# A change to a kernel

A Trainium2 kernel in raw Bass. Each change is traced through the code before it is run; then its result is given, and at the end why.

## The inputs

From the reference program:

~~~python
D_MODEL = 1024
BATCH = 1
SEQ = 256
DEPTH = 2
GRID_W = 64
CTX_LEN = 256
HEAD_DIM = 64
MLA_HEADS = D_MODEL // (2 * HEAD_DIM)
MLA_Q_RANK = 3 * D_MODEL // 8
MLA_KV_RANK = D_MODEL // 4
MLA_NOPE = HEAD_DIM
MLA_ROPE = HEAD_DIM // 2
MLA_QK = MLA_NOPE + MLA_ROPE
MLA_V = HEAD_DIM
NA_HEADS = D_MODEL // (2 * HEAD_DIM)
NA_WIN_ROWS = 8
NA_WIN_COLS = 16
D_IN = MLA_Q_RANK + MLA_KV_RANK + MLA_ROPE + 3 * NA_HEADS * HEAD_DIM
ROPE_THETA = 10000.0
Q_BLOCK = 128
CONV_WIDTH = 31
PEER_HEADS = 8
PEER_N_KEYS = 128
PEER_N_EXPERTS = PEER_N_KEYS * PEER_N_KEYS
PEER_TOPK = 16
PEER_KEY_DIM = 256
PEER_TOKEN_BLOCK = 128
EPS = 1e-6
CHUNK = 64
RMS_EPS = 1e-6
D_FF = 2816
DA_HEADS = 4
DA_HEAD_DIM = 64
DA_V_DIM = 2 * DA_HEAD_DIM
DA_WIDTH = DA_HEADS * DA_V_DIM
ML_HEADS = 4
ML_QK_DIM = 64
ML_V_DIM = 128
ML_WIDTH = ML_HEADS * ML_V_DIM
ML_CONV = 4
ML_QK_COLS = 2 * ML_HEADS * ML_QK_DIM
MIX_WIDTH = DA_WIDTH + ML_WIDTH
SPLIT_IDX = tuple(int(s) for s in np.cumsum(COLS)[:-1])
def setup_inputs(seed=0):
    out = dict(first_inputs(seed))
    for name, value in second_inputs(seed + 1).items():
        if name != "x":
            out[name + "_2"] = value
    return out
def setup_inputs(seed=0):
    import zlib
    import numpy as np
    out = dict(_drawn_inputs(seed))
    spreads = {}
    factors = {'g_norm1': 2.741,
     'mla_g_qa': 8.0,
     'mla_g_kva': 4.627,
     'mla_g_q': 8.0,
     'mla_g_k': 8.0,
     'na_g_q': 8.0,
     'na_g_k': 8.0,
     'na_rpb': 6.724,
     'conv_b_pw1': 18.234,
     'conv_b_ln': 8.297,
     'ml_conv_b_2': 7.95,
     'g_norm2': 3.027,
     'conv_b_dw': 8.0,
     'conv_g_ln': 2.979,
     'conv_b_pw2': 3.104}
    for name, (base, spread) in spreads.items():
        noise = np.random.default_rng([zlib.crc32(name.encode()), seed]).standard_normal(out[name].shape)
        drawn = base * np.exp(spread * noise) if base else spread * noise
        out[name] = jnp.asarray(drawn.astype(out[name].dtype))
    for name, factor in factors.items():
        out[name] = (out[name] * factor).astype(out[name].dtype)
    return out
~~~

## The kernel

This version passes the check below. Parts that the changes do not touch are left out, as marked.

~~~python
import itertools
import math
from collections import namedtuple
from contextlib import ExitStack
import numpy as np
import concourse.bass as bass
from concourse import mybir
F32 = mybir.dt.float32
F32R = mybir.dt.float32r
U32 = mybir.dt.uint32
ALU = mybir.AluOpType
ACT = mybir.ActivationFunctionType
AX_X = mybir.AxisListType.X
P = 128
D = 1024
KC = D // P
T = 256
TB = T // P
# ... lines 19 to 27 left out
FF_TILES = 2816 // P
# ... lines 29 to 39 left out
SLOTS = 4
HALF = D // 2
# ... lines 42 to 48 left out
PICKS = H * TB * TOPK
# ... lines 50 to 91 left out
PHASES = [("ada", 0), ("attn", 0), ("peer", 0), ("conv", 0), ("peer", 1)]
for _l in range(LAYERS):
    PHASES += [("ffn", 2 * _l), ("mix", _l), ("ffn", 2 * _l + 1)]
BLOCKS = [ph for ph in PHASES if ph[0] in ("ffn", "mix")]
Use = namedtuple("Use", "unit first per")
Product = namedtuple("Product", "bank use per on_tile unit ready ready_per")
class Plan:
# ... lines 99 to 126 left out
    def products(self, period, times=1, tiles=None):
# ... lines 128 to 184 left out
        before, plan.bank_set = plan.bank_set, banks
# ... lines 186 to 302 left out
def bass_two_blocks(nc, stream, mod_rows_in, c_rows, x_cols, ctx_cols, cols_in, const_in, tab_attn, tab_mix, rpb_windows, keys_in, gain_rows,
# ... lines 304 to 307 left out
    with ExitStack() as ctx:
        def sb(name, shape, dt=F32):
            return ctx.enter_context(nc.sbuf_tensor(name, shape, dt))
        def sem(name):
            return ctx.enter_context(nc.semaphore(name))
        weights = sb("weights", [P, SLOTS, D])
# ... lines 314 to 331 left out
        ps = ctx.enter_context(nc.psum_tensor("ps", [P, 8, 512], F32))
        h_tok = h_res[:, :, :].rearrange("p c t -> p (c t)").rearrange("p (b n) -> p b n", b=TB)
        x_tok = sq[:, :].rearrange("p (b n) -> p b n", b=TB)
        row_root = sb("row_root", [P, 4, TB])
# ... lines 336 to 340 left out
        def y_tok(b):
            return ps[:, 2 * b:2 * b + 2, :].rearrange("p b n -> p (b n)")
# ... lines 343 to 410 left out
        V = carve([("diags", EARLY_TAPS * P), ("pad", KC * PAD), ("acc", KC * T), ("sg", 4 * T), ("tmp", 2 * T), ("rows", 3 * D)])
# ... lines 412 to 417 left out
        M = carve([("z", 16 * T), ("vd", TB * 512), ("vl", TB * 512), ("tab", 6 * T), ("rt", 2 * 2 * T),
# ... lines 419 to 421 left out
        z = M["z"].rearrange("p (c t) -> p c t", c=16)
        vd = M["vd"].rearrange("p (b n) -> p b n", b=TB)
        vl = M["vl"].rearrange("p (b n) -> p b n", b=TB)
        cos_d, sin_d = M["tab"][:, 0:T], M["tab"][:, T:2 * T]
        da_mask = M["tab"][:, 2 * T:4 * T].rearrange("p (b k) -> p b k", b=TB)
        causal = M["tab"][:, 4 * T:6 * T].rearrange("p (b k) -> p b k", b=TB)
        da_rt = M["rt"].rearrange("p (b c t) -> p b c t", b=2, c=2)
        da_sh = M["sh"].rearrange("p (b c t) -> p b c t", b=AHEAD, c=2)
        da_pr = M["pr"].rearrange("p (b c t) -> p b c t", b=AHEAD, c=2)
# ... lines 431 to 436 stand in the diff
        u_t = M["ut"].rearrange("p (b h) -> p b h", b=TB)
        ml_arg = M["arg"].rearrange("p (b s t) -> p b s t", b=2, s=TB)
        ml_e = M["e"].rearrange("p (b s t) -> p b s t", b=2, s=TB)
        ml_w = M["w"].rearrange("p (b s t) -> p b s t", b=2, s=TB)
        ml_emn = M["emn"].rearrange("p (b t) -> p b t", b=2)
        ml_den = M["den"].rearrange("p (b t) -> p b t", b=2)
        heads = [(P, A["qn"], NOPE, "na_g_q"), (P, A["kn"], NOPE, "na_g_k"), (QK, A["qm"][0:QK, :], QK, "g_q"),
                 (QK, A["km"][0:QK, 0:4 * S2], QK, "g_k"), (QK, A["km"][0:QK, 4 * S2:8 * S2], QK, "g_k")]
        halves = lambda a: [a[:, 0:D], a[:, D:2 * D]]
        c_row = mod_flat[:, 0:D]
        row_ring = halves(A["oT"]) + halves(A["pt"]) + [A["spare"], mod_flat[:, D:2 * D], A["ctx"][:, D:2 * D]]
        late_rows = [V["rows"][:, D * k:D * (k + 1)] for k in range(3)] + \
            [R["uv"][:, D * (TAP_ROWS + k):D * (TAP_ROWS + k + 1)] for k in range(LATE_ROWS - 3)]
# ... lines 450 to 454 left out
        SPLIT_BASE, PART_BASE = {}, {}
        for f in range(2 * LAYERS):
            key = ("ffn", f)
            SPLIT_BASE[key], PART_BASE[key] = 3 * FF_TILES * f, 5 * FF_TILES * f
        A_BASE = {key: KC * place for place, key in enumerate(BLOCKS)}
        PARTS = {key: 5 * FF_TILES for key in PART_BASE}
        slot_loaded = [sem(f"slot_loaded{s}") for s in range(SLOTS)]
        tile_done = [sem(f"tile_done{s}") for s in range(SLOTS)]
        hi_ready = sem("hi_ready")
        lo_first = sem("lo_first")
        part_used = sem("part_used")
# ... lines 466 to 479 left out
        dve_order = sem("dve_order")
# ... lines 481 to 548 left out
        y_first = sem("y_first")
        row_sq = sem("row_sq")
        row_log = sem("row_log")
        rows_rooted = sem("rows_rooted")
        scaled_first = sem("scaled_first")
        scaled_second = sem("scaled_second")
        rows_added = sem("rows_added")
        def value(u, i=0):
            return u.first + u.per * i
        def wait_product(eng, pr, i=0, back=0):
            sems = tile_done if pr.on_tile else bank_ready
# ... lines 560 to 565 left out
        def stream_tile(pl, i, o):
            firsts, body = pl["t_first"], pl["t_body"]
            if o < len(firsts):
                return firsts[o], 0
            k = o - len(firsts)
            return body[k % len(body)], i + k // len(body)
# ... lines 572 to 577 left out
        FEEDS = {k: 8 * (j + 1) for j, k in enumerate(["lat", "ctx", "peer0", "conv", "peer1"])}
        SQUARED = {"peer0": 0, "conv": KC, "peer1": 2 * KC}
        squared = {"peer0": sq[:, :], "conv": R["uv"][:, (TAP_ROWS - 2) * D:TAP_ROWS * D], "peer1": V["pad"][:, 0:KC * T]}
        def scaled_rows(s):
            return x_tok if BLOCKS[s][0] == "ffn" else M["y"].rearrange("p (b n) -> p b n", b=TB)
        def gate_up(s, pr, q, i):
            return ps[:, 0, :] if s and q == 0 and isinstance(i, int) and i == 0 else bank(pr)
        def old_rows(s, b):
            return h_tok[:, b, :] if s else y_tok(b)
# ... lines 587 to 590 left out
        def _(sp):
            sp.dma_start(cols[:, 0:COLS_FIRST], cols_in[:, 0:COLS_FIRST]).then_inc(cols_first, 16)
            def load(slot, before, index):
                if not (isinstance(before, int) and before == 0):
                    sp.wait_ge(tile_done[slot], before)
                sp.dma_start(weights[:, slot:slot + 1, :],
                             stream[bass.ds(index, 1)].rearrange("o p n -> p o n")).then_inc(slot_loaded[slot], 16)
            loads = [x for x in plan.loads if x[2] < n_tiles]
            k = 0
            while k < len(loads):
# ... lines 601 to 612 left out
                if groups > 1 and loads[k][1] == 1:
                    for q in range(SLOTS):
                        slot, use, index = loads[k + q]
# ... lines 616 to 619 left out
                if groups > 1:
                    with sp.Fori(0, groups) as i:
                        for q in range(SLOTS):
                            slot, use, index = loads[k + q]
# ... lines 624 to 626 left out
                for q in range(run):
                    slot, use, index = loads[k + q]
                    load(slot, use - 1, index)
                k += run
            for b in range(TB):
                sp.wait_ge(rows_added, TB * (len(BLOCKS) - 1) + b + 1)
                sp.dma_start(out[:, b, :], h_tok[:, b, :]).then_inc(stored, 16)
            sp.wait_ge(stored, 16 * TB)
        @block.gpsimd
        def _(pool):
# ... lines 637 to 647 left out
            def attn():
# ... lines 649 to 657 left out
                for b in range(TB):
# ... lines 659 to 662 left out
                    pool.tensor_tensor(nb[:, b], nb[:, b], mask.to_broadcast([P, T // GRID_W, H, GRID_W]), ALU.add).then_inc(nb_ready, 1)
                weight_rows(BIAS_AT[-1], EARLY_ROWS)
            def peer(l):
                base = PICKS * l
                for k in range(PICKS):
                    if k % TOPK == 0:
                        pool.wait_ge(expert_ready, CHOICES * l + k // TOPK + 1)
                    if base + k >= PAIR_RING:
                        pool.wait_ge(v_used, base + k - PAIR_RING + 1)
# ... lines 672 to 683 left out
        def _(act):
# ... lines 685 to 732 left out
            def split_high_half(pl, i, o, half):
                t, _ = stream_tile(pl, i, o)
                part = slice(HALF * half, HALF * (half + 1))
                act.activation(w_hi[:, o % 2, part], weights[:, t.unit, part], ACT.Copy).then_inc(hi_ready, 1)
            def split_high(pl, i, o, used):
                t, turn = stream_tile(pl, i, o)
                act.wait_ge(slot_loaded[t.unit], 16 * value(t, turn))
                for half in range(2):
                    used[half]()
                    split_high_half(pl, i, o, half)
            def row_root_of(n, b, row, scale, eps):
                act.activation(x_tok[:, b, :], row, ACT.Square,
                               accum_out=row_root[:, n % 2, b:b + 1]).then_inc(row_sq, 1)
                act.wait_ge(row_sq, TB * n + b + 1)
                root_b = row_root[:, 2 + n % 2, b:b + 1]
                act.activation(root_b, row_root[:, n % 2, b:b + 1], ACT.Ln, scale=scale,
                               bias=const(eps)).then_inc(row_log, 1)
                act.wait_ge(row_log, TB * n + b + 1)
                act.activation(root_b, root_b, ACT.Exp, scale=-0.5).then_inc(rows_rooted, 1)
            def pre_row(s, b):
                if s:
                    act.wait_ge(rows_added, TB * (s - 1) + b + 1)
                else:
                    act.wait_ge(h_turned, 1)
                row_root_of(2 * s, b, old_rows(s, b), 1.0 / D, "eps")
            def scale_last(s):
# ... lines 759 to 768 stand in the diff
                t = PL["mix", l]["t", MIX_SPLIT[o][0], MIX_SPLIT[o][1]]
                part = slice(HALF * half, HALF * (half + 1))
                act.activation(w_hi[:, o % 2, part], weights[:, t.unit, part], ACT.Copy).then_inc(mix_hi, 1)
            def mix_landed(l, o):
                t = PL["mix", l]["t", MIX_SPLIT[o][0], MIX_SPLIT[o][1]]
                act.wait_ge(slot_loaded[t.unit], 16 * value(t))
            def mix_high(l, o):
                mix_landed(l, o)
                for half in range(2):
                    if half and o - 2 < COLUMN_SPLITS:
                        wait_product(act, PL["mix", l][MIX_SPLIT[o - 2]])
                    else:
                        act.wait_ge(mix_used, halves_used(l, o - 2) + half + 1)
                    mix_high_half(l, o, half)
            def open_mix(l):
                act.wait_ge(part_used, PART_BASE["ffn", 2 * l] + PARTS["ffn", 2 * l] - 2)
                mix_landed(l, 0)
                mix_high_half(l, 0, 0)
                mix_high_half(l, 0, 1)
# ... lines 788 to 797 left out
            def start_split(pl, o):
                t, turn = stream_tile(pl, 0, o)
                act.wait_ge(slot_loaded[t.unit], 16 * value(t, turn))
            def open_split(f):
                pl = PL["ffn", f]
                if PART_BASE["ffn", f]:
                    act.wait_ge(part_used, PART_BASE["ffn", f] - 2)
                start_split(pl, 0)
                split_high_half(pl, 0, 0, 0)
                split_high_half(pl, 0, 0, 1)
# ... lines 808 to 814 left out
            def attn():
# ... lines 816 to 850 left out
                act.wait_ge(tile_done[pl["t_vn"][3].unit], pl["t_vn"][3].first)
                for b in range(4):
                    act.activation(vn[:, b, :], ps[:, b, :], ACT.Copy).then_inc(vn_ready, 1)
# ... lines 854 to 894 left out
            def peer(l):
                pl = PL["peer", l]
                key = f"peer{l}"
                base = PICKS * l
# ... lines 899 to 917 left out
                def gelu(first, end):
                    act.wait_ge(dot_done, base + end)
                    act.activation(act_out[:, first:end], act_raw[:, first:end], ACT.Gelu).then_inc(gelu_done, 1)
                def diagonals(n):
                    act.wait_ge(weighed, WEIGHED * l + n + 1)
                    for k in range(SPAN * n, SPAN * (n + 1)):
                        if base + k >= DIAGS:
                            act.wait_ge(v_used, base + k - DIAGS + 1)
# ... lines 926 to 955 left out
                act.wait_ge(v_used, base + PICKS - TOPK)
                for half in range(2):
                    act.activation(y_rows[:, half, :], ps[:, half, :], ACT.Copy).then_inc(y_copied, 1)
            def conv_phase():
# ... lines 960 to 984 left out
                inverse_root(pl["var"], rstd[:, 0, :], D)
# ... lines 986 to 990 left out
            def ffn(f):
                pl = PL["ffn", f]
                l, j = f // 2, f % 2
                s = BLOCKS.index(("ffn", f))
                if s == 0:
                    open_split(f)
# ... lines 997 to 1008 stand in the diff
                gu = pl["gu"]
                base = PART_BASE["ffn", f]
                def silu(q, i):
                    pr = gu[q % 2]
                    wait_product(act, pr, i * 2 + q // 2)
                    act.activation(act_ring[:, q % 2, :], gate_up(s, pr, q, i)[:, 0:T], ACT.Silu).then_inc(act_ready, 1)
                def part(i, n):
                    return lambda: act.wait_ge(part_used, i * 20 + (base + n))
# ... lines 1017 to 1026 left out
                split_high(pl, 0, 2, (part(0, 1), part(0, 2)))
                split_high(pl, 0, 3, (part(0, 3), lambda: wait_product(act, gu[0])))
                silu(0, 0)
                with act.Fori(0, 5) as i:
                    for q in range(4):
# ... lines 1032 to 1054 stand in the diff
                def weights_of(h):
                    pr = pl["spread", h]
                    act.wait_ge(ml_arg_ready, 4 * l + h + 1)
                    taken(act.activation(ml_emn[:, h % 2, :], bank(pr)[:, T:2 * T], ACT.Exp), pr)
                    for n in range(TB):
# ... lines 1060 to 1062 left out
                def values_copy(dst, y0, last):
                    act.wait_ge(mix_used, halves_used(l, MIX_SPLIT.index(last) + 1))
                    for b in range(TB):
                        act.activation(dst[:, b, :], ps[:, y0 + b, :], ACT.Copy).then_inc(v_mix, 1)
# ... lines 1067 to 1106 left out
                for c in range(8):
                    mix_high(l, 7 + c)
                    z_copy(c)
                    if c == 6:
                        act.wait_ge(ml_conv, l + 1)
                        act.activation(M["cv"], M["cv"], ACT.Silu).then_inc(ml_silu, 1)
# ... lines 1113 to 1158 left out
                pair_root(0)
                turn_copy(6)
                turn_copy(7)
                head_copy(3)
# ... lines 1163 to 1170 stand in the diff
                    todo[name](k)
        @block.tensor
        def _(pe):
            def claim(pr, i=0):
                if pr.use > 1:
                    pe.wait_ge(bank_taken[pr.bank], pr.use - 1 + pr.per * i)
            def loaded(t, i=0):
                pe.wait_ge(slot_loaded[t.unit], 16 * value(t, i))
            def finish(ins, pr):
                ins.then_inc(bank_ready[pr.bank], 1)
            def wt(t, k, a=0, b=P):
                return weights[:, t.unit, k * P + a:k * P + b]
            def linear(t, dst, rhs, i=0, start=True, chunks=None, a=0, b=P):
                loaded(t, i)
                for k in range(KC):
                    if chunks is not None:
                        pe.wait_ge(a_ready, chunks - KC + k + 1)
# ... lines 1188 to 1203 left out
            def norm(pr, key):
                pe.wait_ge(squares_ready, NORMS[key] + 1)
                sum_squares(pr, lambda k: sq[:, k * T:(k + 1) * T], KC)
            def ada_block(part, q, i=0):
# ... lines 1208 to 1210 left out
                for m, t in enumerate(tiles[4 * q:4 * q + 4]):
# ... lines 1212 to 1217 left out
                    ins.then_inc(tile_done[t.unit], 1)
# ... lines 1219 to 1240 left out
            def turn(pr, pieces):
# ... lines 1242 to 1245 left out
            def attn():
# ... lines 1247 to 1256 left out
                for m, t in enumerate(pl["t_cq"]):
                    pr = pl["cq"][m]
                    claim(pr)
                    linear(t, bank(pr)[:, 0:T], lat, chunks=FEEDS["lat"] if m == 0 else None) \
                        .then_inc(tile_done[t.unit], 1)
                pe.wait_ge(a_ready, FEEDS["ctx"])
                for m, t in enumerate(pl["t_ckv"]):
                    pr = pl["ckv"][m]
                    claim(pr)
                    linear(t, bank(pr), both).then_inc(tile_done[t.unit], 1)
                t, pr = pl["t_kr"][0], pl["kr"]
                claim(pr)
                linear(t, bank(pr)[NOPE:QK, :], both, b=ROPE).then_inc(tile_done[t.unit], 1)
                for m, t in enumerate(pl["t_qn"]):
                    pr = pl["qn"][m]
                    claim(pr)
                    linear(t, bank(pr)[:, 0:T], lat).then_inc(tile_done[t.unit], 1)
# ... lines 1274 to 1276 left out
                for m, t in enumerate(pl["t_kn"]):
                    pr = pl["kn"][m]
                    claim(pr)
                    linear(t, bank(pr), both).then_inc(tile_done[t.unit], 1)
                head_sums(0)
                for m, t in enumerate(pl["t_vn"]):
# ... lines 1283 to 1291 left out
                    ins.then_inc(tile_done[t.unit], 1)
# ... lines 1293 to 1295 left out
                for j in range(4):
                    pr = pl["qup"][j]
                    claim(pr)
                    for e in range(2):
                        h = 2 * j + e
                        for k, t in enumerate(pl["t_qup"]):
# ... lines 1302 to 1304 left out
                            if h == H - 1:
                                ins.then_inc(tile_done[t.unit], 1)
# ... lines 1307 to 1318 left out
                for b in range(4):
                    pr = pl["vm"][b]
                    claim(pr)
                    for k, t in enumerate(pl["t_kvup"]):
# ... lines 1323 to 1325 left out
                        if b == 3:
                            ins.then_inc(tile_done[t.unit], 1)
# ... lines 1328 to 1343 left out
                for what, i in pl["order"]:
# ... lines 1345 to 1356 left out
                    elif what == "T":
                        pe.wait_ge(probs_ready, i + 1)
                        turn(pr, [(bank(pr)[:, P * k:P * (k + 1)], probs[:, i % AHEAD, P * k:P * (k + 1)], P)
                                  for k in range(4)])
                    else:
# ... lines 1362 to 1364 left out
                        for k in range(4):
                            for e in range(2):
                                ins = pe.matmul(bank(pr)[64 * e:64 * (e + 1), 0:T],
                                                v[:, k, 64 * (hh + e):64 * (hh + e + 1)],
                                                p_turn[(2 * i + e) % 4][:, k, :], start=(k == 0), stop=(k == 3),
                                                skip_group_check=True)
                        finish(ins, pr)
                wait_taken(pe, pl["O", H - 1])
                for m, t in enumerate(pl["t_out"]):
                    pr = pl["out"][m]
                    claim(pr)
                    linear(t, bank(pr)[:, 0:T], lambda k: oT[:, k, :]).then_inc(tile_done[t.unit], 1)
# ... lines 1377 to 1383 stand in the diff
                    for _ in range(SEAM_PRODUCTS):
# ... lines 1385 to 1392 stand in the diff
                                               scaled_rows(s)[:, b, P * c:P * (c + 1)], const("ident"))
                        if b:
                            finish(ins, pr)
            def half_split(half, t, turn, count):
                if half == 0:
                    pe.wait_ge(lo_first, count)
                else:
                    pe.wait_ge(tile_done[t.unit], value(t, turn))
            def first_matrix(pl, i, o, count, dst, chunks=None):
                t, turn = stream_tile(pl, i, o)
                for k in range(KC):
                    if k % 4 == 0:
                        half_split(k // 4, t, turn, count)
                    if chunks is not None:
                        pe.wait_ge(a_lo_ready, chunks + k + 1)
# ... lines 1408 to 1411 left out
                    if k == 3:
                        ins.then_inc(part_used, 1)
                return ins
            def y_rows_of(tb, half, o, b, start):
                at = slice(P * tb, P * (tb + 1))
                cut = slice(HALF * half, HALF * (half + 1))
                for n, (v, w) in enumerate(((v_hi, w_hi), (v_lo, w_hi), (v_hi, w_lo))):
                    ins = pe.matmul(ps[:, 2 * tb + half, :], v[:, b, at], w[:, o % 2, cut],
                                    start=(start and n == 0), stop=False, skip_group_check=True)
                return ins
            def second_matrix(pl, i, o, count, b, start=False):
                t, turn = stream_tile(pl, i, o)
                for half in range(2):
                    half_split(half, t, turn, count)
# ... lines 1426 to 1439 stand in the diff
                def query(h):
                    for t, pr in zip(pl["t_query"][2 * h:2 * h + 2], pl["query"][h]):
                        claim(pr)
                        chunks = FEEDS[f"peer{l}"] if h == 0 and pr is pl["query"][0][0] else None
                        linear(t, bank(pr)[:, 0:T], lambda k: a_in[:, k, :], chunks=chunks) \
                            .then_inc(tile_done[t.unit], 1)
# ... lines 1446 to 1455 left out
                def values(n):
                    b = n % PER_HEAD // PER_CHOICE
                    for k in range(SPAN * n, SPAN * (n + 1)):
                        pe.wait_ge(diag_ready, TURNED * l + k + 1)
                        pe.wait_ge(pair_landed[k % PAIR_RING], landed(l, k))
                        for half in range(2):
                            ins = pe.matmul(ps[:, 2 * b + half, :], diag[:, k % DIAGS, :],
                                            v_part[:, k % PAIR_RING, HALF * half:HALF * (half + 1)],
                                            start=(k == TOPK * b), stop=(k == (TURNED if b == TB - 1 else PICKS - TOPK * (TB - 1 - b)) - 1),
                                            skip_group_check=True)
# ... lines 1466 to 1495 left out
            def conv_phase():
# ... lines 1497 to 1499 left out
                for c, pr in enumerate(pl["pw1"]):
                    claim(pr)
                    for e in range(2):
                        t = pl["t_pw1"][2 * c + e]
                        linear(t, bank(pr)[:, T * e:T * (e + 1)], lambda k: a_in[:, k, :],
                               chunks=FEEDS["conv"] if c + e == 0 else None).then_inc(tile_done[t.unit], 1)
# ... lines 1506 to 1522 left out
                for m, t in enumerate(pl["t_pw2"]):
                    pr = pl["pw2"][m]
                    claim(pr)
                    linear(t, bank(pr)[:, 0:T], lambda k: a_in[:, k, :]).then_inc(tile_done[t.unit], 1)
                    if m:
                        sum_chunk(PL["peer", 1]["norm"], "peer1", m - 1)
                sum_chunk(PL["peer", 1]["norm"], "peer1", KC - 1)
            def ffn(f):
# ... lines 1531 to 1537 stand in the diff
                    pr = gu[q % 2]
                    o = 3 * q - 1 if q else 0
                    if s and q == 0:
                        pe.wait_ge(rows_added, TB * s)
                    else:
                        claim(pr, i * 2 + q // 2)
                    y = gate_up(s, pr, q, i)
                    first_matrix(pl, i, o, i * 12 + (split + o + 1), y[:, 0:T], chunks).then_inc(part_used, 1)
                    finish(first_matrix(pl, i, o + 1, i * 12 + (split + o + 2), y[:, T:2 * T]), pr)
                def second(q, i, o, start=False):
                    pe.wait_ge(w_ready, i * 4 + (base + q + 1))
                    second_matrix(pl, i, o, i * 12 + (split + o + 1), q % 2, start)
                first(0, 0, A_BASE["ffn", f])
                for q in range(4):
                    first(q + 1, 0)
                    if q == 0 and s == 0:
                        pe.wait_ge(h_kept, TB)
                    second(q, 0, 3 * q + 4, q == 0)
                with pe.Fori(1, 5) as i:
                    for q in range(4):
# ... lines 1558 to 1569 stand in the diff
                    else:
                        t = pl["t", MIX_SPLIT[o][0], MIX_SPLIT[o][1]]
                        pe.wait_ge(tile_done[t.unit], value(t))
                def split_columns(what, c):
                    o, pr = MIX_SPLIT.index((what, c)), pl[what, c]
                    dst = bank(pr)[:, 0:T]
                    claim(pr)
                    for k in range(KC):
                        if k % 4 == 0:
                            split_landed(o, k // 4)
                        if o == 0:
                            pe.wait_ge(a_lo_ready, A_BASE["mix", l] + k + 1)
# ... lines 1582 to 1603 left out
                def values_of(what, y0):
                    def part(m):
                        o = MIX_SPLIT.index((what, m))
                        for j in range(2):
# ... lines 1608 to 1610 left out
                            for b in range(TB):
                                at = slice(P * b, P * (b + 1))
                                for n, (a, w) in enumerate(((a_hi, w_hi), (a_lo, w_hi), (a_hi, w_lo))):
                                    ins = pe.matmul(ps[:, y0 + b, :], a[:, k, at], w[:, o % 2, cut],
                                                    start=(k == 0 and n == 0), stop=(k == KC - 1 and n == 2),
                                                    skip_group_check=True)
# ... lines 1617 to 1644 left out
                def scores(i):
# ... lines 1646 to 1648 left out
                    for c, pr in enumerate((pl["S", i], pl["S_second", i])):
# ... lines 1650 to 1653 left out
                def probs_turn(i):
                    pe.wait_ge(da_probs, 8 * l + i + 1)
                    pr = pl["T", i]
                    turn(pr, [(bank(pr)[:, P * k:P * (k + 1)], da_dif[:, i % AHEAD, P * k:P * (k + 1)], P)
# ... lines 1658 to 1663 left out
                    for k in range(TB):
                        ins = pe.matmul(bank(pr)[:, 0:T], vd[:, k, P * i:P * (i + 1)], da_turn[:, i % 2, k, :],
                                        start=(k == 0), stop=(k == TB - 1))
                    finish(ins, pr)
# ... lines 1668 to 1685 stand in the diff
                for what, i in MIX_ORDER:
                    steps[what](i)
            todo = {"ada": ada, "attn": lambda k: attn(), "peer": peer, "conv": lambda k: conv_phase(),
                    "ffn": ffn, "mix": mix}
# ... lines 1690 to 1692 left out
        def _(dve):
            order = {"n": 0, "i": None, "per": 0}
            def link(ins):
                ins.then_inc(dve_order, 1)
                order["n"] += 1
                n = order["n"]
                dve.wait_ge(dve_order, n if order["i"] is None else order["i"] * order["per"] + n)
# ... lines 1700 to 1741 left out
            def ada_rows(part):
# ... lines 1743 to 1745 left out
                done = KC if part == 3 else 0
# ... lines 1747 to 1752 left out
            def split_low_half(key, pl, i, o, half):
                t, _ = stream_tile(pl, i, o)
                period = len(pl["t_body"])
                dve.wait_ge(hi_ready, i * (2 * period) + (2 * (SPLIT_BASE[key] + o) + half + 1))
                part = slice(HALF * half, HALF * (half + 1))
                dve.tensor_tensor(w_lo[:, o % 2, part], weights[:, t.unit, part],
                                  w_hi[:, o % 2, part].bitcast(F32), ALU.subtract) \
                    .then_inc(lo_first if half == 0 else tile_done[t.unit], 1)
# ... lines 1761 to 1777 left out
            def mix_low(l, o):
                for half in range(2):
                    mix_low_half(l, o, half)
            def mix_low_half(l, o, half):
                t = PL["mix", l]["t", MIX_SPLIT[o][0], MIX_SPLIT[o][1]]
                part = slice(HALF * half, HALF * (half + 1))
                dve.wait_ge(mix_hi, 2 * (SPLITS * l + o) + half + 1)
                dve.tensor_tensor(w_lo[:, o % 2, part], weights[:, t.unit, part],
                                  w_hi[:, o % 2, part].bitcast(F32), ALU.subtract) \
                    .then_inc(mix_lo_first if half == 0 else tile_done[t.unit], 1)
            def scale_first(s):
                dve.wait_ge(rows_rooted, TB * 2 * s + 1)
                dve.tensor_scalar(scaled_rows(s)[:, 0, :], old_rows(s, 0), row_root[:, 2, 0:1], None, ALU.mult) \
                    .then_inc(scaled_first, 1)
            def scale_half(s):
# ... lines 1793 to 1819 stand in the diff
                    dve.scalar_tensor_tensor(out=dst(c), in0=src(c), scalar=g(c), in1=r, op0=ALU.mult,
                                             op1=ALU.mult).then_inc(signal, 1)
            def attn():
                pl = PL["attn"]
                apply_norm("lat", pl["norm"][0], lambda c: h_res[:, c, :], lambda c: gain[:, 0, c:c + 1],
                           lambda c: a2[:, c, 0:T], scaled_ready)
                apply_norm("ctx", pl["norm"][1], lambda c: ctx_t[:, c, :], lambda c: gain[:, 1, c:c + 1],
# ... lines 1827 to 1838 left out
                link(dve.tensor_scalar(q_gain[:, 1:2], col("g_q"), exp_scale_m, None, ALU.mult))
# ... lines 1840 to 1917 left out
            def peer(l):
                pl = PL["peer", l]
                base = PICKS * l
# ... lines 1921 to 1937 left out
                def choose(c):
# ... lines 1939 to 1962 left out
                    dve.scalar_tensor_tensor(out=expert[:, TOPK * c:TOPK * (c + 1)], in0=pick[:, 0, b],
                                             scalar=float(NKEY), in1=pick[:, 1, b], op0=ALU.mult,
                                             op1=ALU.add).then_inc(expert_ready, 1)
# ... lines 1966 to 2012 left out
                dve.wait_ge(v_used, base + TURNED)
# ... lines 2014 to 2029 left out
            def conv_phase():
# ... lines 2031 to 2045 left out
                done = [0]
                def taps(chunks, between=()):
                    for j in range(TAPS):
                        for c in chunks:
# ... lines 2050 to 2053 left out
                            else:
                                dve.wait_ge(tap_done, done[0] - len(chunks) + 1)
# ... lines 2056 to 2073 left out
                taken(dve.scalar_tensor_tensor(out=acc, in0=bank(pr)[:, 0:T].unsqueeze(1).to_broadcast([P, KC, T]),
                                               scalar=-1.0 / D, in1=acc, op0=ALU.mult, op1=ALU.add), pr)
# ... lines 2076 to 2083 left out
                for m, pr in enumerate(pl["pw2"]):
                    wait_product(dve, pr)
                    tmp = pw_tmp[:, m % 2, :]
                    taken(dve.tensor_scalar(tmp, bank(pr)[:, 0:T], col("b_pw2", m), mod[:, 1, 16 + m, 0:1], ALU.add,
                                            ALU.mult), pr)
                    wait_taken(dve, pr)
                    dve.tensor_tensor(h_res[:, m, :], h_res[:, m, :], tmp, ALU.add).then_inc(chunk_added, 1)
                    dve.wait_ge(chunk_added, m + 1)
                    if m < 7:
                        row_dots(73 + m, 74 + m)
                ada_rows(3)
            def ffn(f):
# ... lines 2096 to 2108 stand in the diff
                def gated(q, i):
                    pr = gu[q % 2]
                    j = i * 2 + q // 2
                    dve.wait_ge(act_ready, i * 4 + (F_BASE[f] + q + 1))
# ... lines 2113 to 2125 left out
                split_low(("ffn", f), pl, 0, 2)
                split_low(("ffn", f), pl, 0, 3)
                gated(0, 0)
                with dve.Fori(0, 5) as i:
# ... lines 2130 to 2149 stand in the diff
                dve.reduce_sum(small[:, 32:34], tmp, AX_X).then_inc(lam_sum, 1)
                dve.tensor_scalar(small[:, 36:37], col("subln", l), 1.0 - lam_init, None, ALU.mult)
                neg_lam = small[:, 37:38]
                g = lambda k: grow[0:ML_H, k, :]
                def gate_parts():
# ... lines 2155 to 2157 left out
                    dve.tensor_scalar(g(0), bank(pr)[rows, 0:T], col("b_i", l, rows=rows), None, ALU.add)
                    taken(dve.tensor_scalar(g(1), bank(pr)[forget, 0:T], col("b_f", l, rows=forget), None, ALU.add), pr)
# ... lines 2160 to 2163 left out
                    link(dve.memset(g(5), 1.0))
                def gate_sums():
                    dve.wait_ge(gate_ln, l + 1)
                    link(dve.tensor_tensor(g(4), g(4), g(3), ALU.subtract))
                    link(dve.tensor_tensor_scan(g(3), g(5), g(4), 0.0, ALU.mult, ALU.add))
                    link(dve.tensor_tensor(g(6), g(0), g(3), ALU.subtract))
                    link(dve.tensor_tensor_scan(g(9), g(6), g(6), 0.0, ALU.max, ALU.max))
# ... lines 2171 to 2207 left out
                dve.tensor_scalar(g(2), g(2), 1.0, None, ALU.add).then_inc(gate_e1, 1)
# ... lines 2209 to 2231 left out
                def row_max(i):
                    pr, second = pl["S", i], pl["S_second", i]
                    shift = da_sh[:, i % AHEAD]
                    wait_product(dve, pr)
                    wait_product(dve, second)
# ... lines 2237 to 2241 left out
                    wait_taken(dve, second)
# ... lines 2243 to 2252 left out
                def chunk_arguments(h):
                    pr = pl["spread", h]
                    wait_product(dve, pr)
                    dve.tensor_tensor(ml_arg[:, h % 2], bank(pr)[:, 0:T].unsqueeze(1).to_broadcast([P, TB, T]),
                                      causal, ALU.add).then_inc(ml_arg_ready, 1)
# ... lines 2258 to 2315 left out
                row_max(6)
                difference(5)
                row_max(7)
                difference(6)
# ... lines 2320 to 2327 stand in the diff
                todo[name](k)
def column_tile(w, m):
    part = w[:, P * m:P * (m + 1)]
    out = np.zeros((KC, P, P), np.float32)
    out[:, :, 0:part.shape[1]] = part.reshape(KC, P, -1)
    return out.transpose(1, 0, 2).reshape(P, D)
def gate_columns(w):
    out = np.zeros((D, P), np.float32)
# ... lines 2336 to 2338 left out
def value_tile(w, m):
    return w.reshape(4, 2, P, 512)[m].transpose(1, 0, 2).reshape(P, D)
def wide_tile(w, k):
    out = np.zeros((P, D), np.float32)
    out[:, 0:w.shape[1]] = w[P * k:P * (k + 1)]
    return out
def lay_out_stream(w, n_tiles):
    stream = np.zeros((n_tiles, P, D), np.float32)
# ... lines 2347 to 2361 left out
    for first in (672, 1184):
# ... lines 2363 to 2468 left out
    for half in range(2):
# ... lines 2470 to 2472 left out
    first = np.clip(t % GRID_W - WIN_COLS // 2, 0, GRID_W - WIN_COLS)[:, None]
# ... lines 2474 to 2524 left out
~~~

## The check

Each version is built for the chip and then run in the instruction-level simulator with its race detector on. The run must end, and the outputs must be finite and agree with the reference within bounds. A version can fail by a data race, a semaphore race, a deadlock, NaN or inf, wrong values, a read of memory that it has not written, or a refusal by the build. The simulator fills memory that was never written with NaN and refuses most reads of bytes that still belong to an earlier tile.

## Change 1, to the kernel above

~~~diff
--- before.py
+++ after.py
@@ -431,6 +431,7 @@
         da_dif = M["dif"].rearrange("p (b t) -> p b t", b=AHEAD)
         da_turn = M["pt"].rearrange("p (b k t) -> p b k t", b=2, k=TB)
         gains_post = arena[:, T * NKEY - len(BLOCKS) * D:].rearrange("p (s n) -> p s n", n=D)
+        gained = M["z"][:, 0:TB * D].rearrange("p (b n) -> p b n", b=TB)
         y_t = M["y"].rearrange("p (c t) -> p c t", c=KC)
         conv = M["cv"].rearrange("p (c t) -> p c t", c=4)
         grow = M["g"].rearrange("p (c t) -> p c t", c=10)
@@ -759,10 +760,12 @@
                 act.wait_ge(rows_rooted, TB * (2 * s + 1))
                 act.activation(scaled_rows(s)[:, 1, HALF:D], old_rows(s, 1)[:, HALF:D], ACT.Copy,
                                scale=row_root[:, 2, 1:2]).then_inc(scaled_second, 1)
-            def post_rows(s, done, count, halved):
+            def post_rows(s, done, count, halved, between=None):
                 scale, eps = (4.0 / D, "eps4") if halved else (1.0 / D, "eps")
                 act.wait_ge(y_first, s + 1)
                 row_root_of(2 * s + 1, 0, y_tok(0), scale, eps)
+                if between is not None:
+                    between()
                 act.wait_ge(done, count)
                 row_root_of(2 * s + 1, 1, y_tok(1), scale, eps)
             def mix_high_half(l, o, half):
@@ -997,12 +1000,13 @@
                 if PART_BASE["ffn", f]:
                     act.wait_ge(part_used, PART_BASE["ffn", f])
                 start_split(pl, 1)
+                pre_row(s, 0)
+                pre_row(s, 1)
+                scale_last(s)
                 split_high_half(pl, 0, 1, 0)
-                pre_row(s, 0)
-                split_high_half(pl, 0, 1, 1)
-                pre_row(s, 1)
                 act.preload_act_table(ACT.Silu)
                 split_high_input(("ffn", f), pl, lambda c: col("gains", 48 * l + 32 * j + c))
+                split_high_half(pl, 0, 1, 1)
                 if s == 0:
                     act.wait_ge(y_copied, 2 * TB * LAYERS)
                     act.dma_start(gains_post, gain_rows).then_inc(gains_loaded, 16)
@@ -1032,23 +1036,24 @@
                         step(q, i)
                 step(0, 5)
                 act.preload_act_table_set(ROOT_SET)
-                if s + 1 < len(BLOCKS) and BLOCKS[s + 1][0] == "ffn":
-                    open_split(f + 1)
-                elif s + 1 < len(BLOCKS):
-                    open_mix(BLOCKS[s + 1][1])
-                post_rows(s, part_used, base + PARTS["ffn", f], True)
+                def next_split():
+                    if s + 1 < len(BLOCKS) and BLOCKS[s + 1][0] == "ffn":
+                        open_split(f + 1)
+                    elif s + 1 < len(BLOCKS):
+                        open_mix(BLOCKS[s + 1][1])
+                post_rows(s, part_used, base + PARTS["ffn", f], True, next_split)
             def mix(l):
                 pl = PL["mix", l]
                 place = BLOCKS.index(("mix", l))
                 act.dma_start(M["tab"], tab_mix).then_inc(table_loaded, 16)
                 mix_landed(l, 1)
                 act.wait_ge(part_used, PART_BASE["ffn", 2 * l] + PARTS["ffn", 2 * l])
-                mix_high_half(l, 1, 0)
                 pre_row(place, 0)
-                mix_high_half(l, 1, 1)
                 pre_row(place, 1)
                 scale_last(place)
+                mix_high_half(l, 1, 0)
                 split_high_input(("mix", l), pl, lambda c: col("gains", 48 * l + 16 + c))
+                mix_high_half(l, 1, 1)
                 def z_copy(c):
                     pr = pl["z", c]
                     copy_product(pr, z[:, c, :], bank(pr)[:, 0:T])
@@ -1163,8 +1168,7 @@
                 pair_squares(1)
                 pair_root(1)
                 last = pl["t", "out", 3]
-                open_split(2 * l + 1)
-                post_rows(place, tile_done[last.unit], last.first, False)
+                post_rows(place, tile_done[last.unit], last.first, False, lambda: open_split(2 * l + 1))
             todo = {"ada": ada, "attn": lambda k: attn(), "peer": peer, "conv": lambda k: conv_phase(), "ffn": ffn, "mix": mix}
             for name, k in phases:
                 if name in todo:
@@ -1377,7 +1381,7 @@
                     if m:
                         sum_chunk(PL["peer", 0]["norm"], "peer0", m - 1)
                 sum_chunk(PL["peer", 0]["norm"], "peer0", KC - 1)
-            def turn_rows(s, products, chunks, second):
+            def turn_rows(s, products, chunks):
                 for pr in products:
                     claim(pr)
                 if s:
@@ -1385,8 +1389,8 @@
                         pe.matmul(bank(products[3]), const("ident"), con[:, 0:HALF], start=True, stop=True)
                 for b in range(TB):
                     pe.wait_ge(scaled_first, 2 * s + b + 1)
-                    if b and second:
-                        pe.wait_ge(scaled_second, second)
+                    if b:
+                        pe.wait_ge(scaled_second, s + 1)
                     for j, pr in enumerate(products):
                         for i, c in enumerate(chunks(j)):
                             ins = pe.transpose(bank(pr)[:, T * i + P * b:T * i + P * (b + 1)],
@@ -1426,14 +1430,16 @@
                     for tb in range(TB):
                         ins = y_rows_of(tb, half, o, b, start)
                     ins.then_inc(part_used, 1)
-            def last_matrix(pl, i, o, count, b):
-                t, turn = stream_tile(pl, i, o)
-                for half in range(2):
-                    half_split(half, t, turn, count)
-                    ins = y_rows_of(0, half, o, b, False)
+            def last_matrices(pl, i, outs, counts):
+                for n, o in enumerate(outs):
+                    t, turn = stream_tile(pl, i, o)
+                    for half in range(2):
+                        half_split(half, t, turn, counts[n])
+                        ins = y_rows_of(0, half, o, n, False)
                 ins.then_inc(y_first, 1)
-                for half in range(2):
-                    y_rows_of(1, half, o, b, False).then_inc(part_used, 1)
+                for n, o in enumerate(outs):
+                    for half in range(2):
+                        y_rows_of(1, half, o, n, False).then_inc(part_used, 1)
             def peer(l):
                 pl = PL["peer", l]
                 base = PICKS * l
@@ -1531,7 +1537,7 @@
                 pl = PL["ffn", f]
                 s = BLOCKS.index(("ffn", f))
                 base = W_BASE["ffn", f]
-                turn_rows(s, pl["norm"], lambda j: (j, j + 4), 0)
+                turn_rows(s, pl["norm"], lambda j: (j, j + 4))
                 gu = pl["gu"]
                 split = SPLIT_BASE["ffn", f]
                 def first(q, i, chunks=None):
@@ -1558,12 +1564,11 @@
                         first(q + 1, i)
                         second(q, i, 3 * q + 4)
                 first(1, 5)
-                second(0, 5, 4)
                 pe.wait_ge(w_ready, 5 * 4 + (base + 2))
-                last_matrix(pl, 5, 5, 5 * 12 + (split + 6), 1)
+                last_matrices(pl, 5, (4, 5), (5 * 12 + (split + 5), 5 * 12 + (split + 6)))
             def mix(l):
                 pl = PL["mix", l]
-                turn_rows(BLOCKS.index(("mix", l)), pl["norm"], lambda j: (j, j + 4), l + 1)
+                turn_rows(BLOCKS.index(("mix", l)), pl["norm"], lambda j: (j, j + 4))
                 def split_landed(o, half):
                     if half == 0:
                         pe.wait_ge(mix_lo_first, SPLITS * l + o + 1)
@@ -1668,18 +1673,22 @@
                 def pair_sum(c):
                     pe.wait_ge(y_sq, 4 * l + SUB_ORDER.index(c) + 1)
                     sum_squares(pl["sub", c], lambda k: sq[:, 512 * c:512 * (c + 1)], 1)
+                def output_block(k, b):
+                    t = pl["t", "out", k]
+                    loaded(t)
+                    for half in range(2):
+                        ins = pe.matmul(ps[:, 2 * b + half, :], y_t[:, k, P * b:P * (b + 1)],
+                                        weights[:, t.unit, HALF * half:HALF * (half + 1)],
+                                        start=(k == 4), stop=(k == 3), skip_group_check=True)
+                    return ins
                 def output(k):
                     pe.wait_ge(y_ready, 4 * l + SUB_ORDER.index(k // 2) + 1)
-                    t = pl["t", "out", k]
-                    loaded(t)
-                    for b in range(TB):
-                        for half in range(2):
-                            ins = pe.matmul(ps[:, 2 * b + half, :], y_t[:, k, P * b:P * (b + 1)],
-                                            weights[:, t.unit, HALF * half:HALF * (half + 1)],
-                                            start=(k == 4), stop=(k == 3), skip_group_check=True)
-                        if k == 3 and b == 0:
-                            ins.then_inc(y_first, 1)
-                    ins.then_inc(tile_done[t.unit], 1)
+                    held = (k,) if k not in (2, 3) else () if k == 2 else (2, 3)
+                    ins = output_block(k, 0)
+                    if k == 3:
+                        ins.then_inc(y_first, 1)
+                    for m in held:
+                        output_block(m, 1).then_inc(tile_done[pl["t", "out", m].unit], 1)
                 steps = {"gate": gate, "z": project, "rope": rope, "u": gate_turn, "vl": values_of("vl", 2),
                          "vd": values_of("vd", 0), "spread": spread, "qk": chunk_scores, "num": numerator,
                          "S": scores, "T": probs_turn, "O": head, "sub": pair_sum, "out": output}
@@ -1793,27 +1802,30 @@
                 dve.wait_ge(rows_rooted, TB * (2 * s + 1))
                 dve.tensor_scalar(scaled_rows(s)[:, 1, 0:HALF], old_rows(s, 1)[:, 0:HALF], row_root[:, 2, 1:2],
                                   None, ALU.mult).then_inc(scaled_first, 1)
-            def scale_rest(s):
-                dve.wait_ge(rows_rooted, TB * (2 * s + 1))
-                dve.tensor_scalar(scaled_rows(s)[:, 1, :], old_rows(s, 1), row_root[:, 2, 1:2], None, ALU.mult) \
-                    .then_inc(scaled_first, 1)
-            def open_split(f):
-                for half in range(2):
+            def open_low(s, half):
+                kind, f = BLOCKS[s]
+                if kind == "ffn":
                     split_low_half(("ffn", f), PL["ffn", f], 0, 0, half)
+                else:
+                    mix_low_half(f, 0, half)
             def keep_rows():
                 for b in range(TB):
                     dve.tensor_copy(h_tok[:, b, :], y_tok(b)).then_inc(h_kept, 1)
-            def post_rows(s):
+            def post_rows(s, done, count):
                 if s == 0:
                     dve.wait_ge(gains_loaded, 16)
                     dve.wait_ge(h_kept, TB)
                 else:
                     dve.wait_ge(rows_added, TB * s)
                 for b in range(TB):
+                    if b == 0:
+                        dve.wait_ge(y_first, s + 1)
+                    else:
+                        dve.wait_ge(done, count)
+                    link(dve.tensor_tensor(gained[:, b, :], y_tok(b), gains_post[:, s, :], ALU.mult))
                     dve.wait_ge(rows_rooted, TB * (2 * s + 1) + b + 1)
-                    link(dve.scalar_tensor_tensor(out=x_tok[:, b, :], in0=y_tok(b), scalar=row_root[:, 3, b:b + 1],
-                                                  in1=gains_post[:, s, :], op0=ALU.mult, op1=ALU.mult))
-                    dve.tensor_tensor(h_tok[:, b, :], h_tok[:, b, :], x_tok[:, b, :], ALU.add).then_inc(rows_added, 1)
+                    dve.scalar_tensor_tensor(out=h_tok[:, b, :], in0=gained[:, b, :], scalar=row_root[:, 3, b:b + 1],
+                                             in1=h_tok[:, b, :], op0=ALU.mult, op1=ALU.add).then_inc(rows_added, 1)
             def apply_norm(key, pr, src, g, dst, signal):
                 r = inverse(key, pr)
                 for c in range(KC):
@@ -2096,13 +2108,13 @@
                 pl = PL["ffn", f]
                 l, j = f // 2, f % 2
                 s = BLOCKS.index(("ffn", f))
-                if s == 0:
-                    open_split(f)
+                open_low(s, 0)
                 scale_first(s)
-                split_low_half(("ffn", f), pl, 0, 1, 0)
-                scale_rest(s)
-                split_low_half(("ffn", f), pl, 0, 1, 1)
+                open_low(s, 1)
+                scale_half(s)
                 split_low_input(("ffn", f), pl, lambda c: col("gains", 48 * l + 32 * j + c))
+                for half in range(2):
+                    split_low_half(("ffn", f), pl, 0, 1, half)
                 if s == 0:
                     keep_rows()
                 gu = pl["gu"]
@@ -2130,20 +2142,17 @@
                     for q in range(4):
                         step(q, i)
                 step(0, 5)
-                if s + 1 < len(BLOCKS) and BLOCKS[s + 1][0] == "ffn":
-                    open_split(f + 1)
-                elif s + 1 < len(BLOCKS):
-                    mix_low(BLOCKS[s + 1][1], 0)
-                post_rows(s)
+                post_rows(s, part_used, PART_BASE["ffn", f] + PARTS["ffn", f])
             def mix(l):
                 pl = PL["mix", l]
                 lam_init = 0.8 - 0.6 * math.exp(-0.3 * l)
                 place = BLOCKS.index(("mix", l))
+                open_low(place, 0)
                 scale_first(place)
-                mix_low_half(l, 1, 0)
+                open_low(place, 1)
                 scale_half(place)
-                mix_low_half(l, 1, 1)
                 split_low_input(("mix", l), pl, lambda c: col("gains", 48 * l + 16 + c))
+                mix_low(l, 1)
                 lam = col("lam", 256 * l, 256).rearrange("p (g e n) -> p g e n", g=2, e=2)
                 tmp = small[:, 96:224].rearrange("p (g n) -> p g n", g=2)
                 link(dve.tensor_tensor(tmp, lam[:, :, 0, :], lam[:, :, 1, :], ALU.mult))
@@ -2320,8 +2329,8 @@
                 pair_norm(0)
                 difference(7)
                 pair_norm(1)
-                open_split(2 * l + 1)
-                post_rows(place)
+                last = pl["t", "out", 3]
+                post_rows(place, tile_done[last.unit], last.first)
             todo = {"ada": ada, "attn": lambda k: attn(), "peer": peer, "conv": lambda k: conv_phase(),
                     "ffn": ffn, "mix": mix}
             for name, k in phases:
~~~

### Trace

1. The diff, hunk by hunk.
- New view `gained` = `M["z"][:, 0:TB * D]`, 2048 of z's 16*T = 4096 columns.
- ACT `post_rows` takes a callback `between`, run after row 0's root.
- ACT `ffn`: `pre_row` 0 and 1, then `scale_last`, then the o=1 high halves around `split_high_input`.
- ACT `ffn`/`mix`: the next block's opening split moves into `between`; the `mix` start is reordered in the same way.
- PE `turn_rows` waits `scaled_second >= s + 1` in every block.
- PE `last_matrices` does tiles 4 and 5 for tb 0 (banks 0, 1), increments `y_first`, then does tb 1 (banks 2, 3).
- PE `output` holds back out tile 2's second token block until tile 3.
- DVE: `open_low`, `scale_half` in every block, and `post_rows(s, done, count)` with `gained`.

2. `gained`: do the bytes fit, and who else uses them? z has 16 chunks of 256; `gained` takes chunks 0 to 7. DVE writes it only after `dve.wait_ge(y_first, s + 1)`. In `mix`, the PE's earlier reads of z come before that increment in program order, and matmuls complete in order. The next `z_copy` on ACT follows `pre_row`, which waits on `rows_added`, incremented by the reader of `gained`. What else is carved over z's bytes in the `ffn` phase is in left-out lines, so that part is not judged. DVE's own write and read are ordered by `link`, and reuse in the next block by `dve.wait_ge(rows_added, TB * s)`.

3. Scaled rows: do the counts agree? `scale_first` and `scale_half` give two `scaled_first` increments per block, so `2 * s + b + 1` is right. `scale_last` increments `scaled_second` once and is now called in all blocks, so `s + 1` is right. At s=0, ACT reads `y_tok(1)` columns 512 to 1023 (bank 3) while DVE reads columns 0 to 511 (bank 2), so they use different banks. `keep_rows` later reads bank 3 too, but DVE first waits `hi_ready` for o=1, incremented by ACT activations after `scale_last` in a strict FIFO queue.

4. `last_matrices`: counts and reuse. Before, tile 4 gave two `part_used` increments and tile 5 two. Now tb 1 gives n=0 two, then n=1 two. `open_split` and `open_mix` wait for the total minus 2, which is exactly tile 4's end for both token blocks; it uses `w_hi[:, 0]`, and 4 % 2 = 0, so that half is free. The total stays 110 per ffn. `w_ready` at `5 * 4 + (base + 2)` covers both v halves, and n is b = 0, 1. The lo counts are split + 65 and split + 66, each o + 1. Tile 5's ring half was released by tile 3 in `first(1, 5)`, so no split waits for the delayed increments.

5. Could the callback deadlock? ACT waits `y_first`, roots row 0, waits total minus 2 and the next tile's load, and writes the two high halves. PE reaches the total without ACT's help, since all its splits were made earlier. DVE needs row 0's root, `done`, and row 1's root, and ACT supplies the roots. Next block: DVE `open_low(s, 0)` needs only high halves already issued; `scale_first` needs ACT's `pre_row`, which needs `rows_added`, already given. ACT's `split_high_input` needs the transposes, which need `scale_half` and `scale_last`. DVE's low half of o=1, half 1 follows ACT's input split. No cycle appears.

6. `output`: with k=2, `held` is empty and only block 0 runs. With k=3, block 0 runs and `y_first` rises, then block 1 runs for tiles 2 and 3 with one `tile_done` each. `start=(k == 4)` and `stop=(k == 3)` still bound both groups. `loaded` for tile 2 is waited again while that slot cannot be refilled, as its `tile_done` is still held. `last.first` is reached only with tile 3's block 1, the end of banks 2 and 3.

7. `post_rows` on DVE against ACT: what orders the PSUM reads? Before, DVE's first read of `y_tok(b)` came after `dve.wait_ge(rows_rooted, TB * (2 * s + 1) + b + 1)`, so ACT's Square of the same rows had ended. Now DVE does `dve.wait_ge(y_first, s + 1)` and then `link(dve.tensor_tensor(gained[:, b, :], y_tok(b), ...))`; the `rows_rooted` wait comes after it. ACT does `act.wait_ge(y_first, s + 1)` and `row_root_of(2 * s + 1, 0, y_tok(0), ...)`, whose Square reads the same `y_tok(0)`.

For s=0, both engines are released by the same increment to 1. The DVE waits before it, `gains_loaded` and `h_kept`, were met long ago. Both stream 1024 columns of banks 0 and 1 on all 128 partitions, starting at column 0 together. No semaphore runs from one to the other.

8. Are two reads enough for a fault? The Trainium skill, in "PSUM — Partial Sum Buffer", says that two different engines on one bank and quadrant at the same time collide, and that a ScalarE read against a VectorE read raises the error with wrong data in the readers. The check counts a PSUM bank conflict as a data race. Whether its detector treats a read against a read that way is not shown by the printed lines. Row 1 has the same form: ACT waits `done, count` and Squares `y_tok(1)`, DVE waits the same count and multiplies it. There ACT can be later, since it may still be in `between`, but nothing orders them. PE's write of banks 2 and 3 during row 0 touches other banks.

9. Remaining operands: `tensor_tensor` has one PSUM input and an SBUF gain, which the PSUM rule allows. The fused `scalar_tensor_tensor` has all inputs in SBUF at partition 0 and writes `h_tok` in place. PE's bank 0 reuse for the next gate product waits `rows_added`, after both DVE reads. `x_tok` loses its DVE temporary, and ACT's Squares there follow the PE transposes through `y_first`.

10. Weighing: counts, ring reuse and progress all close. The one unordered pair is ACT's Square against DVE's gain product on banks 0 and 1, released together by `y_first`, first met at the end of the first ffn block, and again on banks 2 and 3. By the skill's rule that is a bank conflict. The forecast is failure by it, with real doubt over whether the detector counts two reads.

Verdict before the run: it fails with a data race (chance of passing: 50 in 100).

### Result

The version failed with a data race.

~~~text
PsumBankConflict: PSUM bank conflict (core 0): Activation READ(ps) and the earlier DVE READ(ps) both use PSUM bank 0, partitions 0-31, and nothing orders them: the earlier instruction is DVE instruction #2556 and engine Activation is only synchronized with DVE instructions through #2555.
Prior Instruction I-19621 : DVE TensorTensor wait:S[y_first]>=1 out=[dt.float32@arena_set:[[32768, 128], [1, 1024]]] in=[dt.float32@ps_set:[[4096, 128], [1, 1024]], dt.float32@arena_set+26624:[[32768, 128], [1, 1024]]] op=AluOpType.mult  update:S[dve_order]++1
Current Instruction I-5119 : ACT Activation wait:S[y_first]>=1 out=[dt.float32@sq_set:[[2048, 128], [1, 1024]], dt.float32@row_root_set+2:[[8, 128], [1, 1]]] in=[dt.float32@ps_set:[[4096, 128], [1, 1024]], 0, 1, 0] func=ActivationFunctionType.Square  update:S[row_sq]++1
~~~

## Trying a fix

Steps 7 and 8 found this fault. The ACT Square (I-5119) and the earlier DVE TensorTensor (I-19621, DVE #2556) both wait only for `y_first` >= 1; both read bank 0, and Activation knows DVE only through #2555. Row 1 needs the same cure.

~~~diff
--- before.py
+++ after.py
@@ -1823,4 +1823,5 @@
                     else:
                         dve.wait_ge(done, count)
+                    dve.wait_ge(row_sq, TB * (2 * s + 1) + b + 1)
                     link(dve.tensor_tensor(gained[:, b, :], y_tok(b), gains_post[:, s, :], ALU.mult))
                     dve.wait_ge(rows_rooted, TB * (2 * s + 1) + b + 1)
~~~

Every Square raises `row_sq` once, so TB * (2 * s + 1) + b + 1 marks exactly the Square of this row, and the DVE product follows it for both rows. The gain product still need not wait for Ln and Exp. ACT needs nothing from that product to issue its Square, so no cycle arises, and later increments follow the counted ones. The main doubt is what left-out lines keep in the arena bytes under `gained`. Chance of passing: 84 in 100.

The patched version passed the check.

The run confirms that the `row_sq` wait clears the conflict and that no further fault showed; the patched version was not run on a chip. The wait cures the pair and gives up the overlap of the gain product with that row's Square. The `y_first` and `done` waits remain and are now implied. "Every Square raises `row_sq` once" is shown for those in `row_root_of`; left-out lines may hold others. Row 1's conflict was never reported.

## Why change 1 failed

The deciding rule, printed in the message and in the Trainium skill's "PSUM — Partial Sum Buffer", is that two engines with nothing to keep them apart in time conflict on one bank and quadrant, reads included. In the kernel before the change, DVE waited `rows_rooted`, which follows the Square, before the only read of `y_tok(b)` in its `post_rows`.

A chip would be harmed when the reads overlap: that page reports ScalarE-read with VectorE-read raising the error on every execute, with wrong data in the readers. This kernel on a chip: not run.

The trace in hindsight. The forecast was right. Step 7 decided it: same banks, same `y_first` release, and the `rows_rooted` wait only after the read. Step 8 doubted whether the detector counts two reads; the message settles that it does.

Step 4 is false in "so no split waits for the delayed increments": the next block's opening split waits for the total minus 2, 108 of 110 within the ffn, which only tile 4's delayed second-token-block increments reach. Progress is unaffected, since PE issues them without ACT's help.

The row 1 pair of steps 8 and 10, banks 2 and 3, is not in the one message printed; the patched version waits `row_sq` there as well. Step 2 left other users of z's bytes to left-out lines.

To carry over. When a PSUM read is moved ahead of a wait to overlap it with another engine's work on the same bank and quadrant, check that a semaphore still orders the two engines: being released by the same producer's increment does not, and two reads conflict as well.
